# A change to a kernel

A Trainium2 kernel in raw Bass for eight cores. Each change is traced through the code before it is run; then its result is given, and at the end why.

## The inputs

From the reference program:

~~~python
D_MODEL = 1024
BATCH = 16
SEQ = 4096
DEPTH = 2
HEAD_DIM = 64
ATTN_WIDTH = D_MODEL // 2
N_Q_HEADS = ATTN_WIDTH // HEAD_DIM
N_KV_HEADS = max(N_Q_HEADS // 4, 1)
Q_PER_KV = N_Q_HEADS // N_KV_HEADS
KV_WIDTH = N_KV_HEADS * HEAD_DIM
WINDOW = 128
BLOCK = 128
CHUNK = 128
SGU_GROUP_DIM = 128
SGU_WIDTH = D_MODEL // 2
SGU_GROUPS = SGU_WIDTH // SGU_GROUP_DIM
ALPHA = (2.0 * DEPTH) ** 0.25
BETA = (8.0 * DEPTH) ** -0.25
LN_EPS = 1e-5
SPLITS = (ATTN_WIDTH, KV_WIDTH, KV_WIDTH, ATTN_WIDTH,
          SGU_WIDTH, SGU_WIDTH, SGU_WIDTH, D_MODEL, D_MODEL)
IN_COLS = sum(SPLITS)
kernel_name = "hybrid_swa_sink_sgu_gated_deepnorm"
def setup_inputs(seed: int = 0) -> dict:
    key = jax.random.key(seed)
    ks = jax.random.split(key, 16)
    L, D = DEPTH, D_MODEL
    x = jax.random.normal(ks[0], (BATCH, SEQ, D), jnp.float32)
    ln_in_g = 1.0 + 0.05 * jax.random.normal(ks[1], (D,), jnp.float32)
    ln_in_b = 0.02 * jax.random.normal(ks[2], (D,), jnp.float32)
    col_scale = jnp.concatenate([
        jnp.ones((ATTN_WIDTH + KV_WIDTH,), jnp.float32),
        jnp.full((KV_WIDTH,), BETA, jnp.float32),
        jnp.ones((ATTN_WIDTH,), jnp.float32),
        jnp.full((SGU_WIDTH,), BETA, jnp.float32),
        jnp.ones((2 * SGU_WIDTH + 2 * D,), jnp.float32)])
    w_in = jax.random.normal(ks[3], (L, D, IN_COLS), jnp.float32) * (D ** -0.5) * col_scale
    b_in = 0.02 * jax.random.normal(ks[4], (L, IN_COLS), jnp.float32)
    sinks = 0.5 * jax.random.normal(ks[5], (L, N_Q_HEADS), jnp.float32)
    vn_g = 1.0 + 0.05 * jax.random.normal(ks[6], (L, SGU_WIDTH), jnp.float32)
    vn_b = 0.02 * jax.random.normal(ks[7], (L, SGU_WIDTH), jnp.float32)
    w_s = jax.random.normal(ks[8], (L, SGU_GROUPS, CHUNK, CHUNK), jnp.float32) * (CHUNK ** -0.5)
    b_s = 1.0 + 0.1 * jax.random.normal(ks[9], (L, SGU_GROUPS, CHUNK), jnp.float32)
    p_a = jax.random.normal(ks[10], (L, ATTN_WIDTH, D), jnp.float32) * (ATTN_WIDTH ** -0.5) * BETA
    p_b = jax.random.normal(ks[11], (L, SGU_WIDTH, D), jnp.float32) * (SGU_WIDTH ** -0.5) * BETA
    w_out = jax.random.normal(ks[12], (L, D, D), jnp.float32) * (D ** -0.5) * BETA
    b_out = 0.02 * jax.random.normal(ks[13], (L, D), jnp.float32)
    ln_g = 1.0 + 0.05 * jax.random.normal(ks[14], (L, D), jnp.float32)
    ln_b = 0.02 * jax.random.normal(ks[15], (L, D), jnp.float32)
    return {"x": x, "ln_in_g": ln_in_g, "ln_in_b": ln_in_b, "w_in": w_in, "b_in": b_in,
            "sinks": sinks, "vn_g": vn_g, "vn_b": vn_b, "w_s": w_s, "b_s": b_s,
            "p_a": p_a, "p_b": p_b, "w_out": w_out, "b_out": b_out,
            "ln_g": ln_g, "ln_b": ln_b}
~~~

## The kernel

This version passes the check below. Parts that the changes do not touch are left out, as marked.

~~~python
import contextlib
import numpy as np
import concourse.bass as bass
import concourse.mybir as mybir
from concourse.bass_utils import run_bass_kernel_spmd
F32 = mybir.dt.float32
BF16 = mybir.dt.bfloat16
AF = mybir.ActivationFunctionType
ALU = mybir.AluOpType
D = 1024
ALPHA = 4.0 ** 0.25
EPS = 1e-5
BIG = 3.0e38
R_SLOTS = 4
N_CORES = 8
S_Q, S_KV, S_VB, S_U, S_GB, S_GA, S_RA, S_RB, S_PB, S_PA, S_WO = 0, 1, 2, 3, 4, 5, 6, 8, 10, 11, 12
N_SLAB = 14
B_Q, B_K, B_U, B_GB, B_GA, B_R, N_BIAS = 0, 4, 5, 9, 13, 17, 33
class _Op:
    __slots__ = ("eng", "fn", "reads", "writes", "chan", "deps", "signal", "ticket", "idx")
    def __init__(self, eng, fn, reads, writes, chan):
        self.eng, self.fn, self.reads, self.writes, self.chan = eng, fn, reads, writes, chan
        self.deps = []
        self.signal = False
        self.ticket = 0
class Prog:
    ENGS = ("pe", "act", "dve", "pool", "sp")
    def __init__(self):
        self.ops = []
        self.last_w = {}
        self.readers = {}
        self.chan_count = {}
        self.chan_batch = {}
    def add(self, eng, fn, reads=(), writes=(), chan=None, batch=False):
        op = _Op(eng, fn, tuple(reads), tuple(writes), chan)
        deps = set()
        for k in op.reads:
            w = self.last_w.get(k)
            if w is not None:
                deps.add(w)
        for k in op.writes:
            w = self.last_w.get(k)
            if w is not None:
                deps.add(w)
            for r in self.readers.get(k, ()):
                deps.add(r)
        deps.discard(op)
        op.deps = list(deps)
        for k in op.reads:
            self.readers.setdefault(k, []).append(op)
        for k in op.writes:
            self.last_w[k] = op
            self.readers[k] = []
        if chan is not None:
            self.chan_count[chan] = self.chan_count.get(chan, 0) + 1
            op.ticket = self.chan_count[chan]
            self.chan_batch[chan] = batch
        op.idx = len(self.ops)
        self.ops.append(op)
        return op
    def emit(self, nc, es):
# ... lines 62 to 72 left out
        esem = {e: es.enter_context(nc.semaphore("e_" + e)) for e in self.ENGS if cnt[e] > 0}
        csem = {c: es.enter_context(nc.semaphore("c_%d" % i)) for i, c in enumerate(self.chan_count)}
        def event(d):
            if d.chan is not None:
                n = self.chan_count[d.chan] if self.chan_batch[d.chan] else d.ticket
                return csem[d.chan], 16 * n
            return esem[d.eng], d.ticket
# ... lines 80 to 112 left out
        with nc.Block() as block:
            @block.tensor
            def _(e):
                run("pe", e)
            @block.scalar
            def _(e):
                run("act", e)
            @block.vector
            def _(e):
                run("dve", e)
            @block.gpsimd
            def _(e):
                run("pool", e)
            @block.sync
            def _(e):
                run("sp", e)
def build(n_tok, seq_len):
    assert n_tok % 1024 == 0 and seq_len % 512 == 0
    NT = n_tok // 512
    SEQT = seq_len // 512
    nc = bass.Bass("TRN2", target_bir_lowering=False)
    es = contextlib.ExitStack()
    P = Prog()
    def dram(name, shape, dt=F32, kind="ExternalInput"):
        return nc.dram_tensor(name, list(shape), dt, kind=kind).ap()
    x_d = dram("x", [n_tok, D])
    y_d = dram("y", [n_tok, D], kind="ExternalOutput")
    wpk = dram("wpk", [2, N_SLAB, 128, 4096])
    cst = dram("cst", [128, 2 * N_BIAS + 48 + 8])
    gbr = dram("gbr", [6, D])
    bout_d = dram("bout", [2, D])
    vbb_d = dram("vbb", [2, 512])
    vb_d = dram("vb", [2, 128])
    sinks_d = dram("sinks", [1, 2 * 2 * 4])
    wsT_d = dram("wsT", [2, 128, 512])
    vnb_d = dram("vnb", [2, 512])
    bs_d = dram("bs", [2, 512])
    ws = [dram("ws%d" % l, [N_SLAB, 128, 4096], BF16, kind="Internal") for l in range(2)]
    def sb(name, shape, dt=F32):
        return es.enter_context(nc.sbuf_tensor(name, list(shape), dt))
    ring = sb("ring", [128, R_SLOTS, 4096], BF16)
    xres = sb("xres", [128, 2, 4, D])
    stg = sb("stg", [128, 2, D])
    xbf = sb("xbf", [128, 4, D], BF16)
    xT = sb("xT", [128, 8, 512], BF16)
    qT = sb("qT", [128, 4, 4, 128], BF16)
    kpad = [sb("kpad%d" % l, [128, 2, 640], BF16) for l in range(2)]
    vcur = sb("vcur", [128, 4, 128], BF16)
    vprev = [sb("vprev%d" % l, [128, 5, 128], BF16) for l in range(2)]
    gaT = sb("gaT", [128, 4, 512], BF16)
    uT = sb("uT", [128, 4, 512], BF16)
    gbT = sb("gbT", [128, 4, 512], BF16)
    tRa = sb("tRa", [128, 8, 512], BF16)
    tRb = sb("tRb", [128, 8, 512], BF16)
    vbg = sb("vbg", [128, 4, 512])
    vnh = sb("vnh", [128, 4, 512], BF16)
    PT = sb("PT", [128, 8, 512], BF16)
    rec = sb("rec", [128, 512])
    t1 = sb("t1", [128, 512])
    mixed = sb("mixed", [128, 2, 512])
    gb = sb("gb", [128, 6, D])
    Cc = [sb("Cc%d" % l, [128, 4, 128]) for l in range(2)]
    mcur = sb("mcur", [128, 512], BF16)
    mprev = [sb("mprev%d" % l, [128, 2, 512], BF16) for l in range(2)]
    vbb = [sb("vbb%d" % l, [128, 512], BF16) for l in range(2)]
    vbc = [sb("vbc%d" % l, [128, 128]) for l in range(2)]
    wT_bf = [sb("wTbf%d" % l, [128, 4, 128], BF16) for l in range(2)]
    ident_bf = sb("ident_bf", [128, 128], BF16)
    ones_bf = sb("ones_bf", [128, 64], BF16)
    row0 = sb("row0", [128, 128], BF16)
    cs = sb("cs", [128, 2 * N_BIAS + 48 + 8])
    halfb = sb("halfb", [128, 2, 16])
    bigrow = sb("bigrow", [128, 1])
    rowmask = sb("rowmask", [128, 1])
    neghalf = sb("neghalf", [128, 2])
    sink_sb = sb("sink_sb", [1, 16])
    ones_f = sb("ones_f", [1, 128])
    st = sb("st", [128, 4, 12])
    mv = {k: sb("mv_" + k, [128, 4, 2]) for k in ("p", "i0", "i1", "v")}
    sm = {k: sb("sm_" + k, [128, 3, 4]) for k in ("p", "i0", "i1", "v")}
    def bfm(l, c):
        return cs[:, l * N_BIAS + c:l * N_BIAS + c + 1]
    def gTc(i, kc):
        o = 2 * N_BIAS + i * 8 + kc
        return cs[:, o:o + 1]
    def vng(l, g):
        o = 2 * N_BIAS + 48 + l * 4 + g
        return cs[:, o:o + 1]
    ps = [es.enter_context(nc.psum_tensor("ps%d" % i, [128, 512], F32)) for i in range(8)]
    psT = ps[7][:].bitcast(BF16)
    BD, BO = 5, 6
    POOLS = {"A": [0, 1], "S": [2, 3, 4, 7], "W": [0, 1, 2, 3, 4]}
    bank_ctr = {}
    def next_bank(pool):
        lst = POOLS[pool]
        c = bank_ctr.get(pool, 0)
        bank_ctr[pool] = c + 1
        return lst[c % len(lst)]
    def mm(out, lhsT, rhs, start, stop, reads, writes):
        P.add("pe", lambda e: e.matmul(out, lhsT, rhs, start=start, stop=stop), reads, writes)
    def act(out, in_, func, reads, writes, bias=None, scale=None):
        kw = {}
        if bias is not None:
            kw["bias"] = bias
        if scale is not None:
            kw["scale"] = scale
        P.add("act", lambda e: e.activation(out=out, in_=in_, func=func, **kw), reads, writes)
    def tt(eng, out, in0, in1, op, reads, writes):
        P.add(eng, lambda e: e.tensor_tensor(out=out, in0=in0, in1=in1, op=op), reads, writes)
    def ts(eng, out, in0, s1, op0, reads, writes, s2=None, op1=None):
        if op1 is None:
            P.add(eng, lambda e: e.tensor_scalar(out=out, in0=in0, scalar1=s1, scalar2=None, op0=op0), reads, writes)
        else:
            P.add(eng, lambda e: e.tensor_scalar(out=out, in0=in0, scalar1=s1, scalar2=s2, op0=op0, op1=op1),
                  reads, writes)
    def stt(out, in0, s, op0, in1, op1, reads, writes):
        P.add("dve", lambda e: e.scalar_tensor_tensor(out=out, in0=in0, scalar=s, in1=in1, op0=op0, op1=op1),
              reads, writes)
    def copy(eng, out, in_, reads, writes):
        P.add(eng, lambda e: e.tensor_copy(out=out, in_=in_), reads, writes)
    def memset(eng, ap, v, writes):
        P.add(eng, lambda e: e.memset(ap, v), (), writes)
    def dma(eng, out, in_, reads, writes, chan, batch=False):
        P.add(eng, lambda e: e.dma_start(out=out, in_=in_), reads, writes, chan=chan, batch=batch)
    def aff(ap, pattern, op, cm, key):
        P.add("pool", lambda e: e.affine_select(out=ap, in_=ap, pattern=pattern, compare_op=op, fill=0.0,
                                                 base=0, channel_multiplier=cm), (key,), (key,))
    for j in range(4):
        dma("sp", xres[:, 0, j, :], x_d[j * 128:(j + 1) * 128, :], (), (("xres", 0, j),), ("xr", 0, j))
    dma("sp", cs[:], cst, (), (("cs",),), "c_cs")
    dma("sp", gb[:, 0, :], gbr[0].partition_broadcast(128), (), (("gb", 0),), "c_g0")
    dma("sp", gb[:, 1, :], gbr[1].partition_broadcast(128), (), (("gb", 1),), "c_g0b")
    dma("sp", sink_sb[:], sinks_d, (), (("sink",),), "c_sk")
    for l in range(2):
        dma("sp", vbc[l][:], vb_d[l].partition_broadcast(128), (), (("vbc", l),), ("c_vbc", l))
    memset("dve", ident_bf[:], 1.0, (("ident",),))
    memset("dve", neghalf[:], -0.5, (("neghalf",),))
    aff(ident_bf[:], [[1, 128]], ALU.is_equal, -1, ("ident",))
    def cvt(l, s):
        n = 2048 if s == S_KV else 4096
        dma("pool", ws[l][s][:, 0:n], wpk[l, s][:, 0:n], (), (("cvt", l, s),), ("cvt", l, s), batch=True)
    for s in range(2):
        cvt(0, s)
    memset("dve", bigrow[:], 0.0, (("bigrow",),))
    memset("dve", bigrow[0:1, :], BIG, (("bigrow",),))
    memset("dve", rowmask[:], 1.0, (("rowmask",),))
    memset("dve", rowmask[0:1, :], 0.0, (("rowmask",),))
    memset("dve", ones_bf[:], 1.0, (("ones_bf",),))
    memset("dve", ones_f[:], 1.0, (("ones_f",),))
    memset("dve", row0[:], 0.0, (("row0",),))
    memset("dve", row0[0:1, :], 1.0, (("row0",),))
    for l in range(2):
        memset("dve", kpad[l][:], 0.0, (("kpad", l),))
        memset("dve", vbb[l][:], 0.0, (("vbb", l),))
    memset("dve", mcur[:], BIG, (("mcur",),))
    aff(mcur[:].rearrange("p (g t) -> p g t", g=4), [[0, 4], [1, 128]], ALU.is_ge, -1, ("mcur",))
    for l in range(2):
        memset("dve", mprev[l][:], BIG, (("mprev", l),))
        aff(mprev[l][:].rearrange("p h (g t) -> p (h g) t", g=4), [[0, 8], [-1, 128]], ALU.is_gt, 1, ("mprev", l))
    for s in range(2, N_SLAB):
        cvt(0, s)
    act(sink_sb[:], sink_sb[:], AF.Exp, (("sink",),), (("sink",),))
    for l in range(2):
        for h in range(8):
            hk, g = h // 4, h % 4
            ts("dve", mprev[l][0:1, hk, g * 128:(g + 1) * 128], ones_f[:],
               sink_sb[0:1, l * 8 + h:l * 8 + h + 1], ALU.mult, (("sink",), ("ones_f",)), (("mprev", l),))
        ts("dve", halfb[:, l, :], cs[:, l * N_BIAS + B_R:l * N_BIAS + B_R + 16], 0.5, ALU.mult,
           (("cs",),), (("halfb", l),))
    def setup_late():
        for i in range(2, 6):
            dma("sp", gb[:, i, :], gbr[i].partition_broadcast(128), (), (("gb", i),), ("c_g", i))
        for l in range(2):
            w = vbg[:, l, :]
            wk = ("vbg", l)
            vbk = ("vbg", 2 + l)
            dma("sp", w, wsT_d[l], (), (wk,), ("c_ws", l))
            dma("sp", vbg[:, 2 + l, :], vnb_d[l].partition_broadcast(128), (), (vbk,), ("c_vn", l))
            dma("sp", mixed[:, l, :], bs_d[l].partition_broadcast(128), (), (("mixed", l),), ("c_bs", l))
            dma("sp", t1[0:1, :] if l == 0 else rec[0:1, :], vbb_d[l:l + 1, :], (),
                (("t1",) if l == 0 else ("rec",),), ("c_vbb", l))
            aff(w.rearrange("p (g t) -> p g t", g=4), [[0, 4], [1, 128]], ALU.is_ge, -1, wk)
            copy("dve", wT_bf[l][:].rearrange("p g t -> p (g t)"), w, (wk,), (("wT", l),))
            b = BD if l == 0 else BO
            for g in range(4):
                mm(ps[b][:, g * 128:(g + 1) * 128], vbg[:, 2 + l, g * 128:(g + 1) * 128], w[:, g * 128:(g + 1) * 128],
                   True, True, (wk, vbk), (("ps", b),))
            tt("dve", Cc[l][:].rearrange("p g t -> p (g t)"), ps[b][:], mixed[:, l, :], ALU.add,
               (("ps", b), ("mixed", l)), (("Cc", l),))
            copy("dve", vbb[l][0:1, :], t1[0:1, :] if l == 0 else rec[0:1, :],
                 (("t1",) if l == 0 else ("rec",),), (("vbb", l),))
    def resid_bias(l):
        src = stg[:, l, :]
        dma("sp", src, bout_d[l].partition_broadcast(128), (), (("stg", l),), ("c_bo", l))
        i = 2 * l + 1
        stt(gb[:, i, :], src, 1.0 / ALPHA, ALU.mult, gb[:, i, :], ALU.add, (("stg", l), ("gb", i)), (("gb", i),))
    stages = []
    for i in range(NT // 2):
        stages += [(2 * i, 0), (2 * i + 1, 0), (2 * i, 1), (2 * i + 1, 1)]
    NS = len(stages)
    slab_seq = []
    for s, (t, l) in enumerate(stages):
        slab_seq += [(l, S_Q), (l, S_KV)]
        if s > 0:
            pl = stages[s - 1][1]
            slab_seq += [(pl, S_WO), (pl, S_WO + 1)]
        slab_seq += [(l, k) for k in (S_VB, S_U, S_GB, S_GA, S_RA, S_RA + 1, S_RB, S_RB + 1, S_PB, S_PA)]
    slab_seq += [(stages[-1][1], S_WO), (stages[-1][1], S_WO + 1)]
    wst = {"load": 0, "cur": 0}
    def issue_load():
        n = wst["load"]
        if n >= len(slab_seq):
            return
        wst["load"] = n + 1
        l, s = slab_seq[n]
        slot = n % R_SLOTS
        w = 2048 if s == S_KV else 4096
        dma("sp", ring[:, slot, 0:w], ws[l][s][:, 0:w], (("cvt", l, s),), (("ring", slot),), ("ring", slot))
    def acquire(l, s, ahead=0):
        n = wst["cur"] + ahead
        assert slab_seq[n] == (l, s), (slab_seq[n], l, s)
        return n % R_SLOTS
    def release(n=1):
        for _ in range(n):
            wst["cur"] += 1
            issue_load()
    def slab8(slot, w=512):
        return ring[:, slot, 0:8 * w].rearrange("p (k c) -> p k c", k=8)
    def slab4(slot):
        return ring[:, slot, :].rearrange("p (k c) -> p k c", k=4)
    def ln_stats(k, j, src, skey):
        P.add("dve", lambda e: e.bn_stats(out=st[:, j, 0:6], in_=src[:, 0:512]), (skey,), (("st", j),))
        P.add("dve", lambda e: e.bn_stats(out=st[:, j, 6:12], in_=src[:, 512:1024]), (skey,), (("st2", j),))
        P.add("dve", lambda e: e.bn_aggr(out=mv[k][:, j, :], in_=st[:, j, :]), (("st", j), ("st2", j)), (("mv", k, j),))
    def ln_rstd(k, j0, eps):
        js = (j0, j0 + 1)
        ts("dve", sm[k][:, 0, j0:j0 + 2], mv[k][:, j0:j0 + 2, 1], eps, ALU.add,
           tuple(("mv", k, j) for j in js), (("sm0", k, j0),))
        tt("pool", sm[k][:, 1, j0:j0 + 2], sm[k][:, 0, j0:j0 + 2], neghalf[:], ALU.pow,
           (("sm0", k, j0), ("neghalf",)), (("sm1", k, j0),))
    def ln_bias(k, j0):
        js = (j0, j0 + 1)
        stt(sm[k][:, 2, j0:j0 + 2], mv[k][:, j0:j0 + 2, 0], -1.0, ALU.mult, sm[k][:, 1, j0:j0 + 2], ALU.mult,
            tuple(("mv", k, j) for j in js) + (("sm1", k, j0),), (("sm2", k, j0),))
    def ln_apply(k, j, out, okey, src, skey):
        j0 = j & ~1
        act(out, src, AF.Identity, (skey, ("sm1", k, j0), ("sm2", k, j0)), (okey,),
            bias=sm[k][:, 2, j:j + 1], scale=sm[k][:, 1, j:j + 1])
    def ln_gb(buf, j, gi, after=None):
        d = xres[:, buf, j, :]
        key = ("xres", buf, j)
        tt("pool", d, d, gb[:, gi, :], ALU.mult, (key, ("gb", gi)), (key,))
        tt("pool", d, d, gb[:, gi + 1, :], ALU.add, (key, ("gb", gi + 1)), (key,))
        if after is not None:
            after()
    def transposes(kc2, gi):
        for h in range(2):
            kc = 2 * kc2 + h
            for j in range(4):
                o = psT[:, h * 512 + j * 128:h * 512 + (j + 1) * 128]
                i = xbf[:, j, kc * 128:(kc + 1) * 128]
                P.add("pe", (lambda o, i: lambda e: e.transpose(out=o, in_=i, identity=ident_bf[:]))(o, i),
                      (("xbf", j), ("ident",)), (("ps", 7),))
        for h in range(2):
            kc = 2 * kc2 + h
            act(xT[:, kc, :], psT[:, h * 512:(h + 1) * 512], AF.Identity, (("ps", 7), ("cs",)), (("xT", kc),),
                bias=gTc(gi + 1, kc), scale=gTc(gi, kc))
    XT = tuple(("xT", kc) for kc in range(8))
    def fm_tile(slot, col, pool, w=512):
        b = next_bank(pool)
        sl = slab8(slot, w)
        for kc in range(8):
            mm(ps[b][:], sl[:, kc, col * 128:(col + 1) * 128], xT[:, kc, :], kc == 0, kc == 7,
               (("ring", slot), ("xT", kc)), (("ps", b),))
        return b
    def region_qkv(s):
        t, l = stages[s]
        first = t % SEQT == 0
        slot = acquire(l, S_Q)
        for c in range(4):
            b = fm_tile(slot, c, "W")
            act(qT[:, :, c, :], ps[b][:].rearrange("p (j q) -> p j q", j=4), AF.Identity, (("ps", b), ("cs",)),
                (("qT", c),), bias=bfm(l, B_Q + c))
        release()
        slot = acquire(l, S_KV)
        if not first:
            copy("pool", kpad[l][:, :, 0:128], kpad[l][:, :, 512:640], (("kpad", l),), (("kpad", l),))
            copy("pool", vprev[l][:, 0, :], vprev[l][:, 4, :], (("vprev", l),), (("vprev", l),))
        b = fm_tile(slot, 0, "W", 256)
        for hk in range(2):
            r = slice(64 * hk, 64 * hk + 64)
            act(kpad[l][r, hk, 128:640], ps[b][r, :], AF.Identity, (("ps", b), ("cs",)), (("kpad", l),),
                bias=cs[r, l * N_BIAS + B_K:l * N_BIAS + B_K + 1])
        b = next_bank("W")
        sl = slab8(slot, 256)
        for j in range(4):
            for kc in range(8):
                mm(ps[b][:, j * 128:(j + 1) * 128], xT[:, kc, j * 128:(j + 1) * 128], sl[:, kc, 128:256],
                   kc == 0, kc == 7, (("ring", slot), ("xT", kc)), (("ps", b),))
        tt("dve", vcur[:], ps[b][:].rearrange("p (j d) -> p j d", j=4),
           vbc[l][:].unsqueeze(1).to_broadcast([128, 4, 128]), ALU.add, (("ps", b), ("vbc", l)), (("vcur",),))
        ts("dve", vprev[l][:, 1:5, :], vcur[:], rowmask[:, 0:1], ALU.mult, (("vcur",), ("rowmask",)),
           (("vprev", l),))
        release()
    def region_out(s, hooks):
        t, l = stages[s]
        buf = t % 2
        last = l == 1
        MT = tuple(("tRb", m) for m in range(8))
        so = [acquire(l, S_WO), acquire(l, S_WO + 1, 1)]
        gi = 2 * (l + 1)
        def second(j):
            if not last:
                ln_apply("p", j, xbf[:, j, :], ("xbf", j), xres[:, buf, j, :], ("xres", buf, j))
            ln_apply("p", j, xres[:, buf, j, :], ("xres", buf, j), xres[:, buf, j, :], ("xres", buf, j))
        def third(j):
            def out_dma():
                r0 = t * 512 + j * 128
                dma("sp", y_d[r0:r0 + 128, :], xres[:, buf, j, :], (("xres", buf, j),), (("y", t, j),),
                    ("yo", buf, j))
            ln_gb(buf, j, gi, out_dma if last else None)
        for j in range(4):
            for h in range(2):
                b = next_bank("W")
                sl = slab8(so[h])
                for kc in range(8):
                    mm(ps[b][:], tRb[:, kc, j * 128:(j + 1) * 128], sl[:, kc, :], kc == 0, kc == 7,
                       (("ring", so[h]),) + MT, (("ps", b),))
                z = xres[:, buf, j, h * 512:(h + 1) * 512]
                stt(z, z, 2.0 * ALPHA, ALU.mult, ps[b][:], ALU.add, (("xres", buf, j), ("ps", b)),
                    (("xres", buf, j),))
            ln_stats("p", j, xres[:, buf, j, :], ("xres", buf, j))
            if j % 2 == 1:
                ln_rstd("p", j - 1, 4.0 * EPS)
            if j == 3:
                ln_bias("p", 0)
                second(0)
                second(1)
        release(2)
        hooks.setdefault(("vb", 0), []).append(lambda: (ln_bias("p", 2), third(0)))
        hooks.setdefault(("vb", 1), []).append(lambda: second(2))
        hooks.setdefault(("vb", 2), []).append(lambda: (second(3), third(1)))
        hooks.setdefault(("u", 0), []).append(lambda: third(2))
        hooks.setdefault(("u", 2), []).append(lambda: third(3))
    def run_hooks(hooks, k):
        for f in hooks.get(k, ()):
            f()
# ... lines 460 to 462 left out
        def load(j):
            r0 = t1_ * 512 + j * 128
            dma("sp", stg[:, j % 2, :], x_d[r0:r0 + 128, :], (), (("stg", j % 2),), ("stg", j % 2))
        def stats(j0):
            for j in (j0, j0 + 1):
                ln_stats(k, j, stg[:, j % 2, :], ("stg", j % 2))
            ln_rstd(k, j0, EPS)
        def apply(j0):
            ln_bias(k, j0)
            for j in (j0, j0 + 1):
                ln_apply(k, j, xbf[:, j, :], ("xbf", j), stg[:, j % 2, :], ("stg", j % 2))
# ... lines 474 to 479 left out
    def resid_hooks(s, hooks):
        t, l = stages[s]
        buf, k = t % 2, "i%d" % (t % 2)
        def load(j):
            r0 = t * 512 + j * 128
            dma("sp", xres[:, buf, j, :], x_d[r0:r0 + 128, :], (), (("xres", buf, j),), ("xr", buf, j))
        def fin(j):
            d, key = xres[:, buf, j, :], ("xres", buf, j)
            ln_apply(k, j, d, key, d, key)
            ln_gb(buf, j, 0)
        for j in range(4):
            hooks.setdefault(("gb", j), []).append((lambda j: lambda: load(j))(j))
            hooks.setdefault(("r", 2 + 4 * j), []).append((lambda j: lambda: fin(j))(j))
    def region_mid(s, hooks):
# ... lines 494 to 496 left out
        def vb_norm(j0):
            for j in (j0, j0 + 1):
                ts("dve", vnh[:, j, :], vbg[:, j, :], mv["v"][:, j, 0:1], ALU.subtract,
                   (("vbg", j), ("mv", "v", j), ("sm1", "v", j0)), (("vnh", j),),
                   s2=sm["v"][:, 1, j:j + 1], op1=ALU.mult)
# ... lines 502 to 518 left out
            b = fm_tile(slot, c, "W")
# ... lines 520 to 526 left out
        def sgu(g):
            b = next_bank("S")
            for j in range(4):
                mm(ps[b][:, j * 128:(j + 1) * 128], vnh[:, j, g * 128:(g + 1) * 128], wT_bf[l][:, g, :], True, True,
                   (("vnh", j), ("wT", l)), (("ps", b),))
            mi = g % 2
            stt(mixed[:, mi, :].rearrange("p (j t) -> p j t", j=4), ps[b][:].rearrange("p (j t) -> p j t", j=4),
                vng(l, g), ALU.mult, Cc[l][:, g, :].unsqueeze(1).to_broadcast([128, 4, 128]), ALU.add,
                (("ps", b), ("cs",), ("Cc", l)), (("mixed", mi),))
        def ybm(g):
            tt("dve", gbT[:, g, :], mixed[:, g % 2, :], uT[:, g, :], ALU.mult, (("mixed", g % 2), ("uT", g)),
               (("gbT", g),))
        slot = acquire(l, S_GB)
        for c in range(4):
            b = fm_tile(slot, c, "W")
            act(gbT[:, c, :], ps[b][:], AF.Silu, (("ps", b), ("cs",)), (("gbT", c),), bias=bfm(l, B_GB + c))
            tt("pool", uT[:, c, :], uT[:, c, :], gbT[:, c, :], ALU.mult, (("uT", c), ("gbT", c)), (("uT", c),))
            run_hooks(hooks, ("gb", c))
        release()
        slot = acquire(l, S_GA)
        for c in range(4):
            b = fm_tile(slot, c, "W")
            act(gaT[:, c, :], ps[b][:], AF.Silu, (("ps", b), ("cs",)), (("gaT", c),), bias=bfm(l, B_GA + c))
            sgu(c)
            if c >= 1:
                ybm(c - 1)
            run_hooks(hooks, ("ga", c))
        ybm(3)
        release()
    def region_attn(s, hooks):
        t, l = stages[s]
        first = t % SEQT == 0
        def scores(j, hk):
            for kb in ((1,) if (first and j == 0) else (0, 1)):
                b = next_bank("S")
                mm(ps[b][:], kpad[l][:, hk, (j + kb) * 128:(j + kb + 1) * 128],
                   qT[:, j, :, :].rearrange("p c q -> p (c q)"), True, True,
                   (("kpad", l),) + tuple(("qT", c) for c in range(4)), (("ps", b),))
                pi = (j % 2) * 4 + hk * 2 + kb
                act(PT[:, pi, :], ps[b][:], AF.Exp, (("ps", b),), (("PT", pi),), scale=0.125)
                if kb == 0:
                    stt(PT[:, pi, :], PT[:, pi, :], bigrow[:, 0:1], ALU.max, mprev[l][:, hk, :], ALU.min,
                        (("PT", pi), ("bigrow",), ("mprev", l)), (("PT", pi),))
                else:
                    tt("dve", PT[:, pi, :], PT[:, pi, :], mcur[:], ALU.min, (("PT", pi), ("mcur",)), (("PT", pi),))
        def pv(j):
            no_prev = first and j == 0
            kbs = (1,) if no_prev else (0, 1)
            for kb in kbs:
                for hk in range(2):
                    pi = (j % 2) * 4 + hk * 2 + kb
                    mm(ps[BD][64 * hk:64 * hk + 64, :], ones_bf[:], PT[:, pi, :], kb == kbs[0],
                       kb == 1 and not no_prev, (("PT", pi), ("ones_bf",)), (("ps", BD),))
            if no_prev:
                for hk in range(2):
                    mm(ps[BD][64 * hk:64 * hk + 64, :], ones_bf[0:1, :], mprev[l][0:1, hk, :], False, True,
                       (("mprev", l), ("ones_bf",)), (("ps", BD),))
            for kb in kbs:
                for hk in range(2):
                    pi = (j % 2) * 4 + hk * 2 + kb
                    v = vprev[l][:, j, :] if kb == 0 else vcur[:, j, :]
                    mm(ps[BO][64 * hk:64 * hk + 64, :], v[:, 64 * hk:64 * hk + 64], PT[:, pi, :], kb == kbs[0],
                       kb == 1, (("PT", pi), ("vprev", l) if kb == 0 else ("vcur",)), (("ps", BO),))
            P.add("dve", lambda e: e.reciprocal(out=rec[:], in_=ps[BD][:]), (("ps", BD),), (("rec",),))
            tt("dve", t1[:], ps[BO][:], rec[:], ALU.mult, (("ps", BO), ("rec",)), (("t1",),))
            ga = gaT[:, :, j * 128:(j + 1) * 128]
            GK = tuple(("gaT", c) for c in range(4))
            tt("dve", ga, t1[:].rearrange("p (c q) -> p c q", c=4), ga, ALU.mult, (("t1",),) + GK, GK)
        events = {}
        for j in range(4):
            events.setdefault(4 * j - 1, []).append((lambda j: lambda: scores(j, 0))(j))
            events.setdefault(4 * j, []).append((lambda j: lambda: scores(j, 1))(j))
            events.setdefault(4 * j + 2, []).append((lambda j: lambda: pv(j))(j))
        for f in events.get(-1, ()):
            f()
        for i in range(16):
            if i % 4 == 0:
                slot = acquire(l, S_RA + i // 4)
            b = fm_tile(slot, i % 4, "A")
            dst, dk = (tRa, "tRa") if i < 8 else (tRb, "tRb")
            act(dst[:, i % 8, :], ps[b][:], AF.Tanh, (("ps", b), ("halfb", l)), ((dk, i % 8),),
                bias=halfb[:, l, i:i + 1], scale=0.5)
            for f in events.get(i, ()):
                f()
            run_hooks(hooks, ("r", i))
            if i % 4 == 3:
                release()
    def region_merge(s):
        t, l = stages[s]
        gi = None
        if s + 1 < NS:
            gi = 2 * stages[s + 1][1]
        for which, src, dst, key in ((S_PB, gbT, tRb, "tRb"), (S_PA, gaT, tRa, "tRa")):
            slot = acquire(l, which)
            sl = slab4(slot)
            skey = "gbT" if which == S_PB else "gaT"
            for m in range(8):
                b = next_bank("W")
                for kc in range(4):
                    mm(ps[b][:], sl[:, kc, m * 128:(m + 1) * 128], src[:, kc, :], kc == 0, kc == 3,
                       (("ring", slot), (skey, kc)), (("ps", b),))
                stt(dst[:, m, :], dst[:, m, :], 1.0, ALU.add, ps[b][:], ALU.mult, ((key, m), ("ps", b)), ((key, m),))
                if which == S_PA:
                    tt("pool", tRb[:, m, :], tRa[:, m, :], tRb[:, m, :], ALU.add, (("tRa", m), ("tRb", m)),
                       (("tRb", m),))
                elif m % 2 == 1 and gi is not None:
                    transposes(m // 2, gi)
            release()
# ... lines 635 to 645 left out
    resid_bias(0)
    resid_bias(1) if False else None
    setup_late()
    for j in range(4):
# ... lines 650 to 654 left out
    for s in range(NS):
        hooks = {}
        region_qkv(s)
        if s > 0:
            region_out(s - 1, hooks)
        if s + 1 < NS and stages[s + 1][1] == 0:
            lnin_hooks(s, hooks)
        if stages[s][1] == 0 and s > 0:
            resid_hooks(s, hooks)
        region_mid(s, hooks)
        region_attn(s, hooks)
        region_merge(s)
    hooks = {}
    region_out(NS - 1, hooks)
    for k in (("vb", 0), ("vb", 1), ("vb", 2), ("u", 0), ("u", 2)):
        run_hooks(hooks, k)
    P.emit(nc, es)
    es.close()
    return nc
_CACHE = {}
def _get_nc(n_tok, seq_len):
    key = (n_tok, seq_len)
    if key not in _CACHE:
        _CACHE[key] = build(n_tok, seq_len)
    return _CACHE[key]
_HEADS = np.array([(p // 64 * 4 + c) * 64 + p % 64 for c in range(4) for p in range(128)])
def _slab(cols):
    n = cols.shape[1]
    return cols.reshape(8, 128, n).transpose(1, 0, 2).reshape(128, 8 * n)
def _pack_layer(w_in, p_a, p_b, w_out):
    kv = _slab(w_in[:, 512:768])
    out = [_slab(w_in[:, 0:512][:, _HEADS]), np.concatenate([kv, np.zeros_like(kv)], axis=1),
           _slab(w_in[:, 1792:2304]), _slab(w_in[:, 1280:1792]), _slab(w_in[:, 2304:2816]),
           _slab(w_in[:, 768:1280][:, _HEADS])]
    out += [_slab(w_in[:, 2816 + i * 512:2816 + (i + 1) * 512]) for i in range(4)]
    out.append(p_b.reshape(4, 128, D).transpose(1, 0, 2).reshape(128, 4 * D))
    out.append(p_a[_HEADS].reshape(4, 128, D).transpose(1, 0, 2).reshape(128, 4 * D))
    out += [_slab(w_out[:, i * 512:(i + 1) * 512]) for i in range(2)]
    return np.stack(out)
def _fm(v):
    return v.reshape(-1, 128).T
def _bias_layer(b):
    return np.concatenate([_fm(b[0:512][_HEADS]), _fm(b[512:640]), _fm(b[1280:1792]), _fm(b[2304:2816]),
                           _fm(b[768:1280][_HEADS]), _fm(b[2816:4864])], axis=1)
def _run(x, p, n_cores=N_CORES):
    B, S, _ = x.shape
# ... lines 701 to 705 left out
    cst = np.concatenate([_bias_layer(p["b_in"][0]), _bias_layer(p["b_in"][1])] + [_fm(r) for r in rows]
                         + [_fm(p["vn_g"][0]), _fm(p["vn_g"][1])], axis=1)
    shared = {
        "wpk": f(np.stack([_pack_layer(p["w_in"][l], p["p_a"][l], p["p_b"][l], p["w_out"][l]) for l in range(2)])),
        "cst": f(cst), "gbr": f(np.stack(rows)), "bout": p["b_out"],
        "vbb": f(p["b_in"][:, 1792:2304]), "vb": f(p["b_in"][:, 640:768]),
        "sinks": p["sinks"].reshape(1, 16),
        "wsT": f(p["w_s"].transpose(0, 3, 1, 2).reshape(2, 128, 512)),
        "vnb": p["vn_b"], "bs": p["b_s"].reshape(2, 512),
    }
    xf = f(x).reshape(n_cores, n_tok, D)
    in_maps = [dict(shared, x=xf[c]) for c in range(n_cores)]
    res = run_bass_kernel_spmd(nc, in_maps, core_ids=list(range(n_cores)))
    out = np.stack([np.asarray(r["y"]) for r in res.results], axis=0)
    return out.reshape(B, S, D).astype(np.float32)
def kernel(x, ln_in_g, ln_in_b, w_in, b_in, sinks, vn_g, vn_b, w_s, b_s, p_a, p_b, w_out, b_out, ln_g, ln_b):
    params = dict(ln_in_g=ln_in_g, ln_in_b=ln_in_b, w_in=w_in, b_in=b_in, sinks=sinks, vn_g=vn_g, vn_b=vn_b,
                  w_s=w_s, b_s=b_s, p_a=p_a, p_b=p_b, w_out=w_out, b_out=b_out, ln_g=ln_g, ln_b=ln_b)
    return _run(np.asarray(x), params)
~~~

## The check

Each version is built for the chip and then run in the instruction-level simulator with its race detector on. The run must end, and the outputs must be finite and agree with the reference within bounds. A version can fail by a data race, a semaphore race, a deadlock, NaN or inf, wrong values, a read of memory that it has not written, or a refusal by the build. The simulator fills memory that was never written with NaN and refuses most reads of bytes that still belong to an earlier tile. The race detector takes semaphore waits and drains, with what follows from them, as order. Queue order serves between TensorE's matmuls and transposes, except in the row-tile case below; on another engine it does not order a compute instruction's write after an earlier compute instruction's read, whatever the distance. It also counts as data races, when nothing orders them, two engines on one PSUM bank and 32-partition quadrant, reads included; two matmuls from different row tiles of one tiling mode into one bank and quadrant; and two Pool instructions in which different Q7 cores both read or both write the same 16 partitions, the cores being counted from each operand's start partition. A wait on an engine's compute instruction covers its earlier compute instructions. Most reads of SBUF or PSUM bytes last written under another tensor's name are refused, padding included.

## Change 1, to the kernel above

~~~diff
--- before.py
+++ after.py
@@ -10,7 +10,7 @@
 D = 1024
 ALPHA = 4.0 ** 0.25
 EPS = 1e-5
-BIG = 3.0e38
+NEG = -3.0e38
 R_SLOTS = 4
 N_CORES = 8
 S_Q, S_KV, S_VB, S_U, S_GB, S_GA, S_RA, S_RB, S_PB, S_PA, S_WO = 0, 1, 2, 3, 4, 5, 6, 8, 10, 11, 12
@@ -143,7 +143,7 @@
     bout_d = dram("bout", [2, D])
     vbb_d = dram("vbb", [2, 512])
     vb_d = dram("vb", [2, 128])
-    sinks_d = dram("sinks", [1, 2 * 2 * 4])
+    sinks_d = dram("sinks", [16])
     wsT_d = dram("wsT", [2, 128, 512])
     vnb_d = dram("vnb", [2, 512])
     bs_d = dram("bs", [2, 512])
@@ -157,8 +157,7 @@
     xT = sb("xT", [128, 8, 512], BF16)
     qT = sb("qT", [128, 4, 4, 128], BF16)
     kpad = [sb("kpad%d" % l, [128, 2, 640], BF16) for l in range(2)]
-    vcur = sb("vcur", [128, 4, 128], BF16)
-    vprev = [sb("vprev%d" % l, [128, 5, 128], BF16) for l in range(2)]
+    vbuf = [sb("vbuf%d" % l, [128, 5, 128], BF16) for l in range(2)]
     gaT = sb("gaT", [128, 4, 512], BF16)
     uT = sb("uT", [128, 4, 512], BF16)
     gbT = sb("gbT", [128, 4, 512], BF16)
@@ -166,27 +165,26 @@
     tRb = sb("tRb", [128, 8, 512], BF16)
     vbg = sb("vbg", [128, 4, 512])
     vnh = sb("vnh", [128, 4, 512], BF16)
+    Pq = sb("Pq", [128, 2, 8, 256], BF16)
     PT = sb("PT", [128, 8, 512], BF16)
-    rec = sb("rec", [128, 512])
-    t1 = sb("t1", [128, 512])
+    nmx = sb("nmx", [128, 2, 8])
+    den = sb("den", [128, 2, 8])
+    esk = sb("esk", [128, 2, 8])
+    rcp = sb("rcp", [128, 2, 8])
     mixed = sb("mixed", [128, 2, 512])
     gb = sb("gb", [128, 6, D])
     Cc = [sb("Cc%d" % l, [128, 4, 128]) for l in range(2)]
-    mcur = sb("mcur", [128, 512], BF16)
-    mprev = [sb("mprev%d" % l, [128, 2, 512], BF16) for l in range(2)]
+    band = sb("band", [128, 2, 256], BF16)
     vbb = [sb("vbb%d" % l, [128, 512], BF16) for l in range(2)]
     vbc = [sb("vbc%d" % l, [128, 128]) for l in range(2)]
     wT_bf = [sb("wTbf%d" % l, [128, 4, 128], BF16) for l in range(2)]
     ident_bf = sb("ident_bf", [128, 128], BF16)
-    ones_bf = sb("ones_bf", [128, 64], BF16)
     row0 = sb("row0", [128, 128], BF16)
     cs = sb("cs", [128, 2 * N_BIAS + 48 + 8])
     halfb = sb("halfb", [128, 2, 16])
-    bigrow = sb("bigrow", [128, 1])
-    rowmask = sb("rowmask", [128, 1])
     neghalf = sb("neghalf", [128, 2])
-    sink_sb = sb("sink_sb", [1, 16])
-    ones_f = sb("ones_f", [1, 128])
+    sink_sb = sb("sink_sb", [128, 16])
+    nsink = sb("nsink", [128, 16])
     st = sb("st", [128, 4, 12])
     mv = {k: sb("mv_" + k, [128, 4, 2]) for k in ("p", "i0", "i1", "v")}
     sm = {k: sb("sm_" + k, [128, 3, 4]) for k in ("p", "i0", "i1", "v")}
@@ -201,7 +199,7 @@
     ps = [es.enter_context(nc.psum_tensor("ps%d" % i, [128, 512], F32)) for i in range(8)]
     psT = ps[7][:].bitcast(BF16)
     BD, BO = 5, 6
-    POOLS = {"A": [0, 1], "S": [2, 3, 4, 7], "W": [0, 1, 2, 3, 4]}
+    POOLS = {"A": [0, 1], "S": [2, 3, 4], "T": [5, 7], "W": [0, 1, 2, 3, 4]}
     bank_ctr = {}
     def next_bank(pool):
         lst = POOLS[pool]
@@ -242,7 +240,7 @@
     dma("sp", cs[:], cst, (), (("cs",),), "c_cs")
     dma("sp", gb[:, 0, :], gbr[0].partition_broadcast(128), (), (("gb", 0),), "c_g0")
     dma("sp", gb[:, 1, :], gbr[1].partition_broadcast(128), (), (("gb", 1),), "c_g0b")
-    dma("sp", sink_sb[:], sinks_d, (), (("sink",),), "c_sk")
+    dma("sp", sink_sb[:], sinks_d.partition_broadcast(128), (), (("sink",),), "c_sk")
     for l in range(2):
         dma("sp", vbc[l][:], vb_d[l].partition_broadcast(128), (), (("vbc", l),), ("c_vbc", l))
     memset("dve", ident_bf[:], 1.0, (("ident",),))
@@ -253,32 +251,28 @@
         dma("pool", ws[l][s][:, 0:n], wpk[l, s][:, 0:n], (), (("cvt", l, s),), ("cvt", l, s), batch=True)
     for s in range(2):
         cvt(0, s)
-    memset("dve", bigrow[:], 0.0, (("bigrow",),))
-    memset("dve", bigrow[0:1, :], BIG, (("bigrow",),))
-    memset("dve", rowmask[:], 1.0, (("rowmask",),))
-    memset("dve", rowmask[0:1, :], 0.0, (("rowmask",),))
-    memset("dve", ones_bf[:], 1.0, (("ones_bf",),))
-    memset("dve", ones_f[:], 1.0, (("ones_f",),))
     memset("dve", row0[:], 0.0, (("row0",),))
     memset("dve", row0[0:1, :], 1.0, (("row0",),))
     for l in range(2):
         memset("dve", kpad[l][:], 0.0, (("kpad", l),))
+        memset("dve", vbuf[l][:, 0, :], 0.0, (("vbuf", l),))
         memset("dve", vbb[l][:], 0.0, (("vbb", l),))
-    memset("dve", mcur[:], BIG, (("mcur",),))
-    aff(mcur[:].rearrange("p (g t) -> p g t", g=4), [[0, 4], [1, 128]], ALU.is_ge, -1, ("mcur",))
-    for l in range(2):
-        memset("dve", mprev[l][:], BIG, (("mprev", l),))
-        aff(mprev[l][:].rearrange("p h (g t) -> p (h g) t", g=4), [[0, 8], [-1, 128]], ALU.is_gt, 1, ("mprev", l))
+    memset("dve", band[:], 0.0, (("band",),))
+    memset("dve", band[:, 1, 0:128], NEG, (("band",),))
+    for i in range(2):
+        P.add("pool", (lambda i: lambda e: e.affine_select(
+            out=band[:, i, 128:256], in_=band[:, i, 128:256], pattern=[[-1, 128]], compare_op=ALU.is_ge, fill=NEG,
+            base=0, channel_multiplier=1))(i), (("band",),), (("band",),))
+    P.add("pool", lambda e: e.affine_select(
+        out=band[:, 0, 0:128], in_=band[:, 0, 0:128], pattern=[[1, 128]], compare_op=ALU.is_gt, fill=NEG,
+        base=0, channel_multiplier=-1), (("band",),), (("band",),))
     for s in range(2, N_SLAB):
         cvt(0, s)
-    act(sink_sb[:], sink_sb[:], AF.Exp, (("sink",),), (("sink",),))
+    ts("dve", nsink[:], sink_sb[:], -1.0, ALU.mult, (("sink",),), (("nsink",),))
     for l in range(2):
-        for h in range(8):
-            hk, g = h // 4, h % 4
-            ts("dve", mprev[l][0:1, hk, g * 128:(g + 1) * 128], ones_f[:],
-               sink_sb[0:1, l * 8 + h:l * 8 + h + 1], ALU.mult, (("sink",), ("ones_f",)), (("mprev", l),))
         ts("dve", halfb[:, l, :], cs[:, l * N_BIAS + B_R:l * N_BIAS + B_R + 16], 0.5, ALU.mult,
            (("cs",),), (("halfb", l),))
+    mixed1 = [Pq[0:1, l, :, :].rearrange("p h k -> p (h k)")[:, 0:1024].bitcast(F32) for l in range(2)]
     def setup_late():
         for i in range(2, 6):
             dma("sp", gb[:, i, :], gbr[i].partition_broadcast(128), (), (("gb", i),), ("c_g", i))
@@ -289,8 +283,8 @@
             dma("sp", w, wsT_d[l], (), (wk,), ("c_ws", l))
             dma("sp", vbg[:, 2 + l, :], vnb_d[l].partition_broadcast(128), (), (vbk,), ("c_vn", l))
             dma("sp", mixed[:, l, :], bs_d[l].partition_broadcast(128), (), (("mixed", l),), ("c_bs", l))
-            dma("sp", t1[0:1, :] if l == 0 else rec[0:1, :], vbb_d[l:l + 1, :], (),
-                (("t1",) if l == 0 else ("rec",),), ("c_vbb", l))
+            dma("sp", mixed1[l], vbb_d[l:l + 1, :], (),
+                (("Pq", l),), ("c_vbb", l))
             aff(w.rearrange("p (g t) -> p g t", g=4), [[0, 4], [1, 128]], ALU.is_ge, -1, wk)
             copy("dve", wT_bf[l][:].rearrange("p g t -> p (g t)"), w, (wk,), (("wT", l),))
             b = BD if l == 0 else BO
@@ -299,8 +293,8 @@
                    True, True, (wk, vbk), (("ps", b),))
             tt("dve", Cc[l][:].rearrange("p g t -> p (g t)"), ps[b][:], mixed[:, l, :], ALU.add,
                (("ps", b), ("mixed", l)), (("Cc", l),))
-            copy("dve", vbb[l][0:1, :], t1[0:1, :] if l == 0 else rec[0:1, :],
-                 (("t1",) if l == 0 else ("rec",),), (("vbb", l),))
+            copy("dve", vbb[l][0:1, :], mixed1[l],
+                 (("Pq", l),), (("vbb", l),))
     def resid_bias(l):
         src = stg[:, l, :]
         dma("sp", src, bout_d[l].partition_broadcast(128), (), (("stg", l),), ("c_bo", l))
@@ -397,7 +391,7 @@
         slot = acquire(l, S_KV)
         if not first:
             copy("pool", kpad[l][:, :, 0:128], kpad[l][:, :, 512:640], (("kpad", l),), (("kpad", l),))
-            copy("pool", vprev[l][:, 0, :], vprev[l][:, 4, :], (("vprev", l),), (("vprev", l),))
+            copy("pool", vbuf[l][:, 0, :], vbuf[l][:, 4, :], (("vbuf", l),), (("vbuf", l),))
         b = fm_tile(slot, 0, "W", 256)
         for hk in range(2):
             r = slice(64 * hk, 64 * hk + 64)
@@ -409,10 +403,8 @@
             for kc in range(8):
                 mm(ps[b][:, j * 128:(j + 1) * 128], xT[:, kc, j * 128:(j + 1) * 128], sl[:, kc, 128:256],
                    kc == 0, kc == 7, (("ring", slot), ("xT", kc)), (("ps", b),))
-        tt("dve", vcur[:], ps[b][:].rearrange("p (j d) -> p j d", j=4),
-           vbc[l][:].unsqueeze(1).to_broadcast([128, 4, 128]), ALU.add, (("ps", b), ("vbc", l)), (("vcur",),))
-        ts("dve", vprev[l][:, 1:5, :], vcur[:], rowmask[:, 0:1], ALU.mult, (("vcur",), ("rowmask",)),
-           (("vprev", l),))
+        tt("dve", vbuf[l][:, 1:5, :], ps[b][:].rearrange("p (j d) -> p j d", j=4),
+           vbc[l][:].unsqueeze(1).to_broadcast([128, 4, 128]), ALU.add, (("ps", b), ("vbc", l)), (("vbuf", l),))
         release()
     def region_out(s, hooks):
         t, l = stages[s]
@@ -556,47 +548,68 @@
     def region_attn(s, hooks):
         t, l = stages[s]
         first = t % SEQT == 0
-        def scores(j, hk):
-            for kb in ((1,) if (first and j == 0) else (0, 1)):
+        bd = [band[:, 1 if (first and j == 0) else 0, :] for j in range(4)]
+        def scores(j, cs_):
+            q = j % 2
+            for c in cs_:
                 b = next_bank("S")
-                mm(ps[b][:], kpad[l][:, hk, (j + kb) * 128:(j + kb + 1) * 128],
-                   qT[:, j, :, :].rearrange("p c q -> p (c q)"), True, True,
-                   (("kpad", l),) + tuple(("qT", c) for c in range(4)), (("ps", b),))
-                pi = (j % 2) * 4 + hk * 2 + kb
-                act(PT[:, pi, :], ps[b][:], AF.Exp, (("ps", b),), (("PT", pi),), scale=0.125)
-                if kb == 0:
-                    stt(PT[:, pi, :], PT[:, pi, :], bigrow[:, 0:1], ALU.max, mprev[l][:, hk, :], ALU.min,
-                        (("PT", pi), ("bigrow",), ("mprev", l)), (("PT", pi),))
-                else:
-                    tt("dve", PT[:, pi, :], PT[:, pi, :], mcur[:], ALU.min, (("PT", pi), ("mcur",)), (("PT", pi),))
+                mm(ps[b][:], qT[:, j, c, :], kpad[l][:, :, j * 128:(j + 2) * 128], True, True,
+                   (("kpad", l), ("qT", c)), (("ps", b),))
+                for hk in range(2):
+                    h = 2 * c + hk
+                    o = ps[b][:, hk * 256:(hk + 1) * 256]
+                    si = l * 8 + h
+                    P.add("dve", (lambda o, h, si, m: lambda e: e.tensor_tensor_reduce(
+                        out=o, in0=o, in1=m, scale=-0.125, scalar=nsink[:, si:si + 1], op0=ALU.add, op1=ALU.min,
+                        accum_out=nmx[:, q, h:h + 1]))(o, h, si, bd[j]), (("ps", b), ("band",), ("nsink",)),
+                        (("ps", b), ("nmx", q, c)))
+                for hk in range(2):
+                    h = 2 * c + hk
+                    o = ps[b][:, hk * 256:(hk + 1) * 256]
+                    P.add("act", (lambda o, h: lambda e: e.activation(
+                        out=Pq[:, q, h, :], in_=o, func=AF.Exp, scale=-1.0, bias=nmx[:, q, h:h + 1],
+                        accum_out=den[:, q, h:h + 1]))(o, h), (("ps", b), ("nmx", q, c)),
+                        (("Pq", q), ("den", q)))
+        def norm(j):
+            q = j % 2
+            tt("dve", esk[:, q, :], nmx[:, q, :], sink_sb[:, l * 8:l * 8 + 8], ALU.add,
+               tuple(("nmx", q, c) for c in range(4)) + (("sink",),), (("esk", q),))
+            act(esk[:, q, :], esk[:, q, :], AF.Exp, (("esk", q),), (("esk", q),))
+            tt("dve", den[:, q, :], den[:, q, :], esk[:, q, :], ALU.add, (("den", q), ("esk", q)), (("den", q),))
+            P.add("dve", lambda e: e.reciprocal(out=rcp[:, q, :], in_=den[:, q, :]), (("den", q),), (("rcp", q),))
+            for h in range(8):
+                ts("dve", Pq[:, q, h, :], Pq[:, q, h, :], rcp[:, q, h:h + 1], ALU.mult, (("Pq", q), ("rcp", q)),
+                   (("Pq", q),))
+        def turn(j):
+            q = j % 2
+            for hk in range(2):
+                b = next_bank("T")
+                pt = ps[b][:].bitcast(BF16)
+                for kb in range(2):
+                    for c in range(4):
+                        o = pt[:, (kb * 4 + c) * 128:(kb * 4 + c + 1) * 128]
+                        i = Pq[:, q, 2 * c + hk, kb * 128:(kb + 1) * 128]
+                        P.add("pe", (lambda o, i: lambda e: e.transpose(out=o, in_=i, identity=ident_bf[:]))(o, i),
+                              (("Pq", q), ("ident",)), (("ps", b),))
+                pi = q * 4 + hk * 2
+                copy("dve", PT[:, pi:pi + 2, :], pt.rearrange("p (a k) -> p a k", a=2), (("ps", b),),
+                     (("PT", pi), ("PT", pi + 1)))
         def pv(j):
-            no_prev = first and j == 0
-            kbs = (1,) if no_prev else (0, 1)
-            for kb in kbs:
+            for kb in range(2):
                 for hk in range(2):
                     pi = (j % 2) * 4 + hk * 2 + kb
-                    mm(ps[BD][64 * hk:64 * hk + 64, :], ones_bf[:], PT[:, pi, :], kb == kbs[0],
-                       kb == 1 and not no_prev, (("PT", pi), ("ones_bf",)), (("ps", BD),))
-            if no_prev:
-                for hk in range(2):
-                    mm(ps[BD][64 * hk:64 * hk + 64, :], ones_bf[0:1, :], mprev[l][0:1, hk, :], False, True,
-                       (("mprev", l), ("ones_bf",)), (("ps", BD),))
-            for kb in kbs:
-                for hk in range(2):
-                    pi = (j % 2) * 4 + hk * 2 + kb
-                    v = vprev[l][:, j, :] if kb == 0 else vcur[:, j, :]
-                    mm(ps[BO][64 * hk:64 * hk + 64, :], v[:, 64 * hk:64 * hk + 64], PT[:, pi, :], kb == kbs[0],
-                       kb == 1, (("PT", pi), ("vprev", l) if kb == 0 else ("vcur",)), (("ps", BO),))
-            P.add("dve", lambda e: e.reciprocal(out=rec[:], in_=ps[BD][:]), (("ps", BD),), (("rec",),))
-            tt("dve", t1[:], ps[BO][:], rec[:], ALU.mult, (("ps", BO), ("rec",)), (("t1",),))
+                    mm(ps[BO][64 * hk:64 * hk + 64, :], vbuf[l][:, j + kb, 64 * hk:64 * hk + 64], PT[:, pi, :], kb == 0,
+                       kb == 1, (("PT", pi), ("vbuf", l)), (("ps", BO),))
             ga = gaT[:, :, j * 128:(j + 1) * 128]
             GK = tuple(("gaT", c) for c in range(4))
-            tt("dve", ga, t1[:].rearrange("p (c q) -> p c q", c=4), ga, ALU.mult, (("t1",),) + GK, GK)
+            tt("dve", ga, ps[BO][:].rearrange("p (c q) -> p c q", c=4), ga, ALU.mult, (("ps", BO),) + GK, GK)
         events = {}
         for j in range(4):
-            events.setdefault(4 * j - 1, []).append((lambda j: lambda: scores(j, 0))(j))
-            events.setdefault(4 * j, []).append((lambda j: lambda: scores(j, 1))(j))
-            events.setdefault(4 * j + 2, []).append((lambda j: lambda: pv(j))(j))
+            events.setdefault(4 * j - 1, []).append((lambda j: lambda: scores(j, (0, 1)))(j))
+            events.setdefault(4 * j, []).append((lambda j: lambda: scores(j, (2, 3)))(j))
+            events.setdefault(4 * j + 1, []).append((lambda j: lambda: norm(j))(j))
+            events.setdefault(4 * j + 3, []).insert(0, (lambda j: lambda: turn(j))(j))
+            events.setdefault(4 * j + 4, []).insert(0, (lambda j: lambda: pv(j))(j))
         for f in events.get(-1, ()):
             f()
         for i in range(16):
@@ -611,7 +624,8 @@
             run_hooks(hooks, ("r", i))
             if i % 4 == 3:
                 release()
-    def region_merge(s):
+        return events[16]
+    def region_merge(s, tail):
         t, l = stages[s]
         gi = None
         if s + 1 < NS:
@@ -622,6 +636,9 @@
             skey = "gbT" if which == S_PB else "gaT"
             for m in range(8):
                 b = next_bank("W")
+                if which == S_PB and m == 1:
+                    for f in tail:
+                        f()
                 for kc in range(4):
                     mm(ps[b][:], sl[:, kc, m * 128:(m + 1) * 128], src[:, kc, :], kc == 0, kc == 3,
                        (("ring", slot), (skey, kc)), (("ps", b),))
@@ -662,14 +679,15 @@
         if stages[s][1] == 0 and s > 0:
             resid_hooks(s, hooks)
         region_mid(s, hooks)
-        region_attn(s, hooks)
-        region_merge(s)
+        tail = region_attn(s, hooks)
+        region_merge(s, tail)
     hooks = {}
     region_out(NS - 1, hooks)
     for k in (("vb", 0), ("vb", 1), ("vb", 2), ("u", 0), ("u", 2)):
         run_hooks(hooks, k)
     P.emit(nc, es)
     es.close()
+    mybir.codegen_inst_isa_subclasses(nc)
     return nc
 _CACHE = {}
 def _get_nc(n_tok, seq_len):
@@ -709,7 +727,7 @@
         "wpk": f(np.stack([_pack_layer(p["w_in"][l], p["p_a"][l], p["p_b"][l], p["w_out"][l]) for l in range(2)])),
         "cst": f(cst), "gbr": f(np.stack(rows)), "bout": p["b_out"],
         "vbb": f(p["b_in"][:, 1792:2304]), "vb": f(p["b_in"][:, 640:768]),
-        "sinks": p["sinks"].reshape(1, 16),
+        "sinks": f(p["sinks"].reshape(2, 2, 4).transpose(0, 2, 1).reshape(16)),
         "wsT": f(p["w_s"].transpose(0, 3, 1, 2).reshape(2, 128, 512)),
         "vnb": p["vn_b"], "bs": p["b_s"].reshape(2, 512),
     }
~~~

### Trace

1. Diff in order.
 - `BIG` becomes `NEG = -3.0e38`.
 - `sinks_d` becomes `[16]`, and `sink_sb` becomes `[128, 16]` through a partition broadcast. `nsink` is new.
 - `vcur`/`vprev` merge into `vbuf[l]` `[128, 5, 128]`.
 - `rec`, `t1`, `mcur`, `mprev`, `ones_bf`, `bigrow`, `rowmask`, `ones_f` go. `Pq`, `nmx`, `den`, `esk`, `rcp`, `band` come.
 - Pool "S" loses bank 7; pool "T" = banks 5 and 7.
 - Mask setup is rewritten with `affine_select` on `band`.
 - `setup_late` stages the vb bias row in `Pq` through `mixed1`.
 - `region_qkv` writes `vbuf`.
 - `region_attn` puts queries on partitions: `scores`, `norm`, `turn`, `pv`; the last `pv` moves into `region_merge` as `tail`.
 - `mybir.codegen_inst_isa_subclasses(nc)` is called after emission, and the host reorders `sinks`.

2. Space. Removed bytes per partition: 1024+2560+2048+2048+1024+4096+128+8+64+512 = 13512. Added: 2560+8192+4·64+1024+64+64 = 12160. The total falls.

3. Are the masks right? `band` is zeroed, then `band[:, 1, 0:128]` is NEG. For the current half the select keeps p − t ≥ 0, that is key t ≤ query p. For the previous half of row 0 it keeps t − p > 0, that is key > query. The old masks had key on p: `[[1,128]]`, −1, `is_ge` (query ≥ key) and `[[-1,128]]`, 1, `is_gt` (key > query). They are the same sets transposed. −3.0e38 is inside bf16 range, so it stays finite. The selects chain on key `("band",)`, all starting at partition 0, so each Q7 core keeps its own 16 partitions.

4. Does the score arithmetic overflow or change sign? `out = (s + band) * -0.125` gives −s/8, or +3.75e37 where masked. The `min` starting from `nsink` gives min(−s/8, −sink) = −m. Then `scale=-1.0, bias=nmx` gives exp(s/8 − m), and masked entries give exp(−3.75e37) = 0. `esk` = exp(nmx + sink) = exp(sink − m), and `den + esk` is the softmax-with-sink denominator. At least the diagonal key is unmasked, and m ≥ sink, so nothing overflows.

5. Sink index: `si = l*8 + 2c + hk`. The host does reshape (l, hk, c) then transpose to (l, c, hk), flat index l·8 + 2c + hk. `norm` takes `sink_sb[:, l*8:l*8+8]`, matching h = 2c+hk. The head is hk·4+c, as `_HEADS` packs partition p of column c. Agreement.

6. The score matmul: `qT[:, j, c, :]` is [128 features, 128 queries], and `kpad[l][:, :, j*128:(j+2)*128]` is [128, 2, 256] = 512 columns. `kpad` has the other head's 64 rows at zero from the memset, so columns 0–255 are hk=0 and 256–511 are hk=1. The output is one full 2 KiB bank. The moving operand keeps two free dimensions beside a flat output; element counts agree at 512. For j=3 the slice ends at 640, the buffer's size.

7. Are the two engines ever in one score bank at once? For c, both reductions write `("ps", b)` on DVE; the first exp reads `("ps", b)`, whose last writer is the second reduction. So ACT starts after both. The next matmul into b has both exps among its `readers`. With three banks, scores use 2,3 | 4,2 | 3,4 and so on; a repeat waits through the key. Is `nmx` safe? `("nmx", q, c)` is written by both reductions, read by exps and by `norm`; the j+2 reduction picks up these readers. Closed by the key lists. Semaphore placement in `emit` is in left-out lines and unchanged.

8. Legality. The reduction reads one tensor from PSUM and `band` from SBUF and writes fp32 back to PSUM, within the Trainium skill's PSUM page, which permits at most one PSUM tensor input and requires 4-byte writes. `nsink` is a [128,1] fp32 scalar. Whether this builder call takes a pointer for `scalar` the Trainium skill does not say; the forecast carries that as residual doubt. The added `codegen_inst_isa_subclasses` call would fit an instruction of a subclass needing encoding.

9. Event order by hand. i=−1: scores(0,(0,1)). i=0: scores(0,(2,3)). i=1: norm(0). i=3: `insert(0)` puts turn(0), then scores(1,(0,1)). i=4: pv(0), then scores(1,(2,3)). i=7: turn(1), scores(2,(0,1)). i=15: turn(3). Key 16: pv(3), returned. scores(2) writes `Pq` half 0 after turn(0) at i=3 read it, and depends on it through `("Pq", 0)`. `norm` is traced after all eight exps wrote `("den", q)`. Lambdas use per-call `q`, and loop names are bound through arguments, so late binding does not bite.

10. `turn`. `pt` is 1024 bf16 columns, and block (kb·4+c) takes Pq head 2c+hk, half kb. Its copy fills `PT[:, pi:pi+2, :]` with pi = 4q+2hk, so PT[pi+kb] holds [key, c·128+query]. Each transpose writes 128 contiguous 2-byte slots starting on a 4-byte boundary, the case where the PSUM page says each element lands at its own address. Bank 5 or 7 carries its key; `transposes` in the merge uses `("ps", 7)` too, so the DVE copy precedes those writes. Closed.

11. `pv`. For j=0, kb=0 it reads `vbuf` slot 0, kb=1 slot 1; for j=3 slots 3 and 4. Slots 1–4 are blocks 0–3, and slot 0 is the carried block. At t=0, is slot 0 unwritten? `memset("dve", vbuf[l][:, 0, :], 0.0` closes it, and `kpad` is zeroed as well. At a later sequence's first tile slot 0 is stale but finite and its weight is exactly 0. The two hk groups share bank 6 but write partitions 0–63 and 64–127, so each start flag clears its own quadrants. The gate product reads bank 6 and writes `gaT`; the next `pv` waits on that read.

12. The tail. pv(3) is traced at S_PB, m=1, before any S_PA matmul reads `gaT`, and before the next `region_qkv` rewrites `vbuf`. The bank from `next_bank("W")` was taken before the tail and stays intact, since pv uses only bank 6. Both `region_merge` and its call have the new argument.

13. The `vbuf` carry: Pool copies slot 4 to 0 under `("vbuf", l)`, then DVE writes slots 1–5 (exclusive end) under the same key, so it waits for Pool. Stages per layer run t in order, so slot 4 is tile t−1's last block.

14. Staging: `mixed1[l]` is 1024 bf16 = 512 fp32 on partition 0. The DMA writes key `("Pq", l)`, the DVE copy reads it, and the first exp of q=l waits for that copy. Written and read under one name.

15. Removed names: no printed remaining line uses `ones_bf`, `t1`, `rec`, `BIG` or `rowmask`. `region_mid` and `lnin_hooks` are partly left out, unchanged by the diff.

16. Forecast: no fault was found. The riskiest new access is the in-place PSUM reduction followed by ACT reading the same bank; `(("ps", b), ("nmx", q, c))` in its writes closes it. The remaining doubt is builder acceptance of the pointer `scalar` and the three-dimensional moving operand. The version should pass.

Verdict before the run: it passes the check (chance of passing: 77 in 100).

### Result

The version passed the check. It also gave the right result on a Trainium2 chip.

## Why change 1 passed

A near version read memory that it had not written, or went out of bounds:

~~~text
RuntimeError: Attempt to read data for sbuf tensor vbuf0 (id: 14) accessed memory that's uninitialized
~~~

From that version to this one:

~~~diff
--- before.py
+++ after.py
@@ -256,4 +256,5 @@
     for l in range(2):
         memset("dve", kpad[l][:], 0.0, (("kpad", l),))
+        memset("dve", vbuf[l][:, 0, :], 0.0, (("vbuf", l),))
         memset("dve", vbb[l][:], 0.0, (("vbb", l),))
     memset("dve", band[:], 0.0, (("band",),))
~~~

The change drops a guard. The old `pv` skipped the previous block for the first block of a sequence's first tile (`kbs = (1,) if no_prev else (0, 1)`). The new one always loops `for kb in range(2)`, so at t=0, j=0, kb=0 the matmul takes `vbuf[l][:, j + kb, ...]`, slot 0, as its stationary operand.

Nothing else fills that slot by then: `copy("pool", vbuf[l][:, 0, :], ...)` runs only under `if not first`, and the DVE add writes only `vbuf[l][:, 1:5, :]`. The `band` mask makes the weights there exactly 0, but a zero weight does not prevent the read.

`memset("dve", vbuf[l][:, 0, :], 0.0, (("vbuf", l),))` supplies the bytes, and its key puts it before every reader.

The near version lacks just that line and was refused at `vbuf0`, the layer-0 buffer that runs first. The message names the buffer but no instruction; the reader is likely this first `pv(0)` matmul. The same hole in `vbuf1` was not run. The deciding rule, no read of unwritten memory, comes from the check and the message.

The trace in hindsight. Step 11 decided it: it asked whether slot 0 is unwritten at t=0 and quoted the memset that the near version lacks. Step 16 ranked the in-place PSUM reduction as riskiest; the near run shows a break at slot 0 instead.

Step 7 is false in "scores use 2,3 | 4,2 | 3,4": `sgu` also draws from pool "S", four times per stage, so by the printed lines the first stage's scores start at 3,4 | 2,3 | 4,2. The key argument stands for any order.

The result settles step 8's doubt over the pointer `scalar` and step 16's over the moving operand: both were accepted and gave right values. Steps 7 and 15 leaned on left-out lines of `emit`, `region_mid` and `lnin_hooks`.

To carry over. When a change replaces a skipped first-block read by a masked one, find who writes those bytes before the first trip: a zero weight does not remove the read.
